# A change to a kernel

A Trainium2 kernel in Tile. Each change is traced through the code before it is run; then its result is given, and at the end why.

## The inputs

From the reference program:

~~~python
D_MODEL = 1024
BATCH = 1
SEQ = 256
DEPTH = 1
N_MIXERS = 3
CONF_CONV_WIDTH = 31
POOL_WINDOWS = (2, 4, 8, 16)
POOL_GROUPS = len(POOL_WINDOWS)
POOL_GROUP_DIM = D_MODEL // POOL_GROUPS
SHORT_CONV_WIDTH = 3
FFN_CONV_WIDTH = 3
D_FF = 2816
RMS_EPS = 1e-6
LN_EPS = 1e-5
N_A = (DEPTH + N_MIXERS - 1) // N_MIXERS
N_B = (DEPTH + N_MIXERS - 2) // N_MIXERS
N_C = (DEPTH + N_MIXERS - 3) // N_MIXERS
DEPTH_2 = 2
CHUNK = 64
N_MEM = 256
HEAD_DIM = 64
MIX_WIDTH = (D_MODEL * 3) // 4
N_MIX_HEADS = MIX_WIDTH // HEAD_DIM
MEM_WIDTH = D_MODEL - MIX_WIDTH
N_MEM_HEADS = MEM_WIDTH // HEAD_DIM
DECAY_LORA = 64
AAA_LORA = 64
GATE_LORA = 128
Q_BLOCK = 128
N_MIXERS_2 = 2
N_RWKV = (DEPTH_2 + 1) // 2
N_SB = DEPTH_2 // 2
ALPHA = (2 * DEPTH_2) ** 0.25
BETA = (8 * DEPTH_2) ** -0.25
LNX_EPS = 64e-5
RWKV_SHIFT = 3 * MIX_WIDTH + DECAY_LORA + AAA_LORA + GATE_LORA
RWKV_IN = RWKV_SHIFT + MEM_WIDTH
SB_IN = 3 * MIX_WIDTH + MEM_WIDTH
_drawn_inputs = setup_inputs
def setup_inputs(seed=0):
    out = dict(first_inputs(seed))
    for name, value in second_inputs(seed + 1).items():
        if name != "x":
            out[name + "_2"] = value
    return out
def setup_inputs(seed=0):
    import zlib
    import numpy as np
    out = dict(_drawn_inputs(seed))
    spreads = {}
    factors = {'norm_pre_mix': 3.3,
     'norm_post_mix': 3.123,
     'norm_post_ffn': 3.879,
     'a_pw1_b': 7.69,
     'a_dw_b': 4.049,
     'a_ln_g': 2.985,
     'a_ln_b': 8.0,
     'a_pw2_b': 5.195,
     'f_dw_b': 6.976,
     'rwkv_w_up_2': 8.0,
     'rwkv_k_k_2': 4.919,
     'rwkv_k_a_2': 2.982,
     'rwkv_lnx_g_2': 8.0,
     'rwkv_lnx_b_2': 8.0}
    for name, (base, spread) in spreads.items():
        noise = np.random.default_rng([zlib.crc32(name.encode()), seed]).standard_normal(out[name].shape)
        drawn = base * np.exp(spread * noise) if base else spread * noise
        out[name] = __import__('jax').numpy.asarray(drawn.astype(out[name].dtype))
    for name, factor in factors.items():
        out[name] = (out[name] * factor).astype(out[name].dtype)
    return out
~~~

## The kernel

This version passes the check below. Parts that the changes do not touch are left out, as marked.

~~~python
from contextlib import ExitStack
import numpy as np
import concourse.bass as bass
import concourse.tile as tile
from concourse import mybir
F32 = mybir.dt.float32
F32R = mybir.dt.float32r
AF = mybir.ActivationFunctionType
ALU = mybir.AluOpType
AX = mybir.AxisListType
PSUM = bass.MemoryType.PSUM
P = 128
T = 256
KD = 8
NF = 22
HD = 64
NP = 6
CW = 31
UNIT = 1024
# ... lines 20 to 27 left out
CONV_ORDER = [4, 5, 0, 1, 2, 3, 6, 7]
# ... lines 29 to 33 left out
ALPHA = 4.0 ** 0.25
RMS_EPS = 1e-6
LN_EPS = 1e-5
# ... lines 37 to 89 left out
def lay_out(inp, parts=ALL):
# ... lines 91 to 102 left out
    def square(w, first=0):
# ... lines 104 to 139 left out
    for i in range(2):
        for n in (1, 2):
# ... lines 142 to 146 left out
            if n == 1 and i == 1 and "sb" in parts:
                sb = inp["sb_w_in_2"][0]
# ... lines 149 to 160 left out
class Stream:
# ... lines 162 to 168 left out
        self.raw, self.parts = {}, {}
# ... lines 170 to 172 left out
            t = b.wraw.tile([P, 2 * UNIT], F32, name="wraw", tag="wraw")
# ... lines 174 to 177 left out
        for _ in range(self.n_split, upto):
# ... lines 179 to 184 left out
    def split_hi(self):
        b = self.b
        i, h = divmod(self.n_split + len(self.half), 2)
        if i >= len(self.chunks):
            return
        self.load(i + 1)
        raw = self.raw[i][:, h * UNIT:(h + 1) * UNIT]
        hi = b.whi.tile([P, UNIT], F32R, name="whi", tag="whi")
        b.nc.scalar.copy(out=hi, in_=raw)
        self.half.append((raw, hi))
    def split_lo(self):
        if not self.half:
            return
        b = self.b
        raw, hi = self.half.pop(0)
        lo = b.wlo.tile([P, UNIT], F32R, name="wlo", tag="wlo")
        b.nc.vector.tensor_tensor(out=lo, in0=raw, in1=hi.bitcast(F32), op=ALU.subtract)
        self.parts[self.n_split] = (hi, lo)
        self.n_split += 1
        if self.n_split % 2 == 0:
            i = self.n_split // 2 - 1
            self.raw.pop(i)
            self.load(i + 1 + b.RAW)
    def take(self, ahead=True):
        u = self.n_use
        self.split(u + 1 + (self.b.LEAD if ahead else 0))
        self.n_use += 1
        return self.parts.pop(u)
class Builder:
    RAW = 3
# ... lines 215 to 221 stand in the diff
        self.npool = 0
        e = ctx.enter_context
        self.const = e(tc.tile_pool(name="const", bufs=1))
        self.wraw = e(tc.tile_pool(name="wraw", bufs=self.RAW))
        self.whi = e(tc.tile_pool(name="whi", bufs=self.LEAD + 3))
        self.wlo = e(tc.tile_pool(name="wlo", bufs=self.LEAD + 2))
        self.act = e(tc.tile_pool(name="act", bufs=1))
        self.ps_gu = e(tc.tile_pool(name="ps_gu", bufs=2, space=PSUM))
        self.xr = self.act.tile([P, KD, T], F32, name="xr")
        self.open_x()
        self.ys = self.act.tile([P, KD, 2, T], F32, name="ys")
        self.fillers = None
        self.bg = []
        self.pre = None
    def mark(self, name):
        pass
    def open_x(self):
# ... lines 239 to 246 stand in the diff
    def k(self, name):
        if name == "ident":
            return self.head[:, HEAD:]
        o, n = COFF[name]
        return self.cst[:, o:o + n]
    def pool(self, name, space=None, bufs=1, **kw):
        if space is not None:
            kw["space"] = space
        self.npool += 1
        return self.tc.tile_pool(name=f"{name}{self.npool}", bufs=bufs, reuse_waits="tile", **kw)
    def enter_dense(self, tmp=True):
        self.dense = ExitStack()
        self.ps_st = self.dense.enter_context(self.pool("ps_st", PSUM))
        self.ps_acc = self.dense.enter_context(self.pool("ps_acc", PSUM))
        if tmp:
            self.open_tmp()
    def open_tmp(self):
        self.tmp = self.dense.enter_context(self.pool("tmp", None, 2, side="right"))
    def leave_dense(self):
        self.dense.close()
    def gu_tile(self):
        return self.ps_gu.tile([P, 2, T], F32, name="gu", tag="gu")
    def acc_tile(self, i):
        return self.ps_acc.tile([P, 2, T], F32, name=f"acc{i}", tag=f"acc{i}")
# ... lines 271 to 277 left out
        for _ in range(n):
# ... lines 279 to 285 left out
        ps = self.gu_tile()
        for _ in range(n):
# ... lines 288 to 294 left out
    def mm_lo(self, out, wl, x, start):
        self.nc.tensor.matmul(out, lhsT=wl, rhs=x[:, 0, :], start=start, stop=False,
                              skip_group_check=True)
    def mm3(self, out, wh, wl, x, start, stop):
        mm = self.nc.tensor.matmul
        mm(out, lhsT=wh, rhs=x[:, 0, :], start=start, stop=False, skip_group_check=True)
        mm(out, lhsT=wh, rhs=x[:, 1, :], start=False, stop=False, skip_group_check=True)
        self.mm_lo(out, wl, x, False)
    def mm_wide(self, bank, wh, wl, x, start, stop):
        self.mm_lo(bank[:, 0, :], wl, x, start)
        self.nc.tensor.matmul(bank, lhsT=wh, rhs=x, start=False, stop=stop, skip_group_check=True)
    def gemm_out(self, ps, x):
        for _ in self.gemm_out_parts(ps, x):
            pass
    def gemm_out_parts(self, ps, x):
        wh, wl = self.stream.take()
        for k in range(KD):
            c = slice(k * P, k * P + P)
            self.mm3(ps, wh[:, c], wl[:, c], x[:, k], k == 0, k == KD - 1)
            if k % 2 and k < KD - 1:
                yield 0.66, 1.1 if k == 1 else 0.0, 0.0
    def gemm_wide(self, bank, x):
        wh, wl = self.stream.take()
        for k in range(KD):
# ... lines 319 to 324 stand in the diff
            c = slice(k * P, k * P + P)
            for q in range(3):
                for i, (wh, wl) in enumerate(ws):
# ... lines 328 to 333 stand in the diff
            c = slice(k * P, k * P + P)
            for bank, (_, wl) in zip(banks, ws):
                self.mm_lo(bank[:, 0, :], wl[:, c], x[:, k], k == 0)
            for bank, (wh, _) in zip(banks, ws):
                self.nc.tensor.matmul(bank, lhsT=wh[:, c], rhs=x[:, k], start=False, stop=k == KD - 1,
                                      skip_group_check=True)
    def gemm_tok(self, ps, x, u):
        mm = self.nc.tensor.matmul
        wh, wl = self.stream.take()
        for m in range(4):
            k = 4 * u + m
            c = slice(m * T, m * T + T)
            for i in range(2):
                t = slice(i * P, i * P + P)
                mm(ps[:, i, :], lhsT=x[:, k, 0, t], rhs=wh[:, c], start=k == 0 and i == 0, stop=False,
                   skip_group_check=True)
                mm(ps[:, i, :], lhsT=x[:, k, 0, t], rhs=wl[:, c], start=False, stop=False,
                   skip_group_check=True)
                mm(ps[:, i, :], lhsT=x[:, k, 1, t], rhs=wh[:, c], start=False, stop=k == KD - 1,
                   skip_group_check=True)
            yield
    def gemm_acc(self, acc, x, first):
        for _ in self.gemm_acc_parts(acc, x, first):
            pass
    def gemm_acc_parts(self, acc, x, first):
        wh, wl = self.stream.take()
        for o in range(KD):
            c = slice(o * P, o * P + P)
# ... lines 362 to 368 stand in the diff
                     i == self.NT - 1)
        ws = [self.stream.take(False) for _ in range(2)]
        n = self.NT - 1
        for i0, i1 in ((0, n), (n, n + 1)):
            for b in range(2):
                for i in range(i0, i1):
                    for o in range(2):
                        tile(ws[b], b, o, i)
                if b == 0:
                    self.stream.split_hi()
        self.stream.split_hi()
        self.stream.split_lo()
# ... lines 381 to 387 stand in the diff
        ws = [self.stream.take(False) for _ in range(2)]
        self.stream.split_hi()
        for k in (4, 6, 5, 7):
            b, o = divmod(k, 2)
            for i in range(self.NT):
# ... lines 393 to 399 stand in the diff
                st.sum(4, 5, "dve")
                st.sum(6, 7, "dve")
                st.sum(5, 6, None)
# ... lines 403 to 409 stand in the diff
            for i in range(KD - self.NT):
# ... lines 411 to 466 stand in the diff
            self.stream.split_lo()
        unit(0, 0, 6)
        parts = st.finish_parts(eps, func)
        next(parts)
        unit(0, 6, 8)
# ... lines 472 to 497 stand in the diff
        self.nc.scalar.copy(out=hi, in_=src)
        self.nc.vector.tensor_tensor(out=lo, in0=src, in1=hi.bitcast(F32), op=ALU.subtract)
    def setup(self):
        nc = self.nc
        c = self.const
        first = "first" in self.parts
        x = self.xr.rearrange("p k t -> p (k t)")
        if first:
# ... lines 506 to 514 left out
        if first:
# ... lines 516 to 523 left out
        self.preload(AF.Silu if first else AF.Sqrt)
# ... lines 525 to 537 left out
    def ln_out(self, bc, g, b):
# ... lines 539 to 547 left out
        for i, (k0, k1) in enumerate(groups):
            norm(i, 1)
            for k in range(k0, k1):
                nc.scalar.activation(out=(self.xr if self.last else self.xh)[:, k, :],
                                     in_=self.ys[:, k, 0, :], func=AF.Identity,
                                     scale=g[:, k:k + 1], bias=b[:, k:k + 1])
# ... lines 554 to 564 left out
    def rms_scale(self, bc, src, pairs=None):
        nc = self.nc
        for k0, k1 in pairs or self.apply_tiles():
# ... lines 568 to 583 left out
    def mod_load(self, n):
        for i in range(self.n_mod, min(self.n_mod + n, 48)):
            raw = self.modp.tile([P, UNIT], F32, name="mraw", tag="mraw")
# ... lines 587 to 598 left out
    def open_memory(self):
# ... lines 600 to 602 left out
        mp = self.memp.enter_context(self.pool("memp"))
# ... lines 604 to 614 left out
        self.nc.scalar.copy(out=self.memk, in_=self.mem_ps[0])
        self.nc.scalar.copy(out=self.memv, in_=self.mem_ps[1])
# ... lines 617 to 624 left out
    def ffn(self, conv, st, on_tile, li=None):
        self.mark("ffn")
        with self.pool("ffn") as self.fp:
# ... lines 628 to 637 left out
            def banks(j):
# ... lines 639 to 649 left out
            first = [banks(n), banks(n + 1)]
            (self.gemm_outs if conv else self.gemm_wides)(first[0] + first[1], self.xx)
            for j, bk in enumerate(first):
# ... lines 653 to 655 left out
            for j in range(n + 2, NF):
                bk = banks(j)
                for o in range(2):
                    if conv:
                        self.gemm_out(bk[0][:, o, :], self.xx)
                    else:
                        self.gemm_wide(bk[o], self.xx)
                    advance()
                gate(j, bk)
            self.mark("down")
            self.preload(AF.Sqrt)
            if li is not None:
                self.raw_gains(li)
            i = 0
            for o in range(KD):
                acc = self.acc_tile(o % 4)
                for j in range(NF):
                    if i % 8 == 0:
                        wh, wl = self.stream.take()
                    c = slice(i % 8 * P, i % 8 * P + P)
                    self.mm_wide(acc, wh[:, c], wl[:, c], hs[j], j == 0, j == NF - 1)
                    i += 1
                    if o == 0 and j in (4, 8):
                        advance()
# ... lines 680 to 686 stand in the diff
    def wide_gate(self, banks, j, hh, hl):
        nc = self.nc
        lows = self.fp.tile([P, 2, T], F32, name="lows", tag="lows", bufs=2)
        gs = self.fp.tile([P, 2, T], F32, name="gs", tag="gs", bufs=2)
        g, u = gs[:, 0, :], gs[:, 1, :]
        nc.scalar.copy(out=lows[:, 0, :], in_=banks[0][:, 1, :])
        nc.vector.tensor_tensor(out=g, in0=banks[0][:, 0, :], in1=lows[:, 0, :], op=ALU.add)
        nc.scalar.copy(out=lows[:, 1, :], in_=banks[1][:, 1, :])
        nc.scalar.activation(out=g, in_=g, func=AF.Silu)
        yield
        nc.vector.tensor_tensor(out=u, in0=banks[1][:, 0, :], in1=lows[:, 1, :], op=ALU.add)
        nc.vector.tensor_tensor(out=u, in0=u, in1=g, op=ALU.mult)
        nc.scalar.copy(out=hh, in_=u)
        yield
        nc.vector.tensor_tensor(out=hl, in0=u, in1=hh.bitcast(F32), op=ALU.subtract)
    def pre_gate(self, pre, hh, hl):
        nc = self.nc
        g, u = pre
        nc.scalar.activation(out=g, in_=g, func=AF.Silu)
        yield
        nc.vector.tensor_tensor(out=u, in0=u, in1=g, op=ALU.mult)
        nc.scalar.copy(out=hh, in_=u)
        yield
        nc.vector.tensor_tensor(out=hl, in0=u, in1=hh.bitcast(F32), op=ALU.subtract)
    def conv_gate(self, banks, j, hh, hl):
        nc = self.nc
        gu, = banks
        sg, h = u = [self.fp.tile([P, T], F32, name=f"u{i}", tag=f"u{i}", bufs=2) for i in range(2)]
        for i in range(2):
            f = j + i * NF
            nc.scalar.activation(out=u[i], in_=gu[:, i, :], func=AF.Identity,
                                 scale=self.vec("f_dw_w", 2 * 2 * NF + f), bias=self.vec("f_dw_b", f))
# ... lines 719 to 727 left out
        nc.scalar.copy(out=hh, in_=h)
# ... lines 729 to 740 left out
    def pointwise_conv(self, cp):
# ... lines 742 to 754 left out
        for h, ps in enumerate(rows):
# ... lines 756 to 763 left out
        def add(i, j, n):
            nc.vector.tensor_tensor(out=sq[:, i:i + n, :], in0=sq[:, i:i + n, :], in1=sq[:, j:j + n, :],
                                    op=ALU.add)
        for h, ps in enumerate(rows):
# ... lines 768 to 771 left out
        st, bc = (self.ps_st.tile([P, 2, T], F32, name=nm, tag=nm) for nm in ("st", "bc"))
# ... lines 773 to 799 left out
        nc.scalar.copy(out=rms, in_=bc[:, 0, :])
# ... lines 801 to 808 left out
        bias = self.const.tile([P, 2, KD], F32, name="sbias")
# ... lines 810 to 813 left out
        order = CONV_ORDER
        npe, ndv = N_PE_CONV, KD - N_PE_CONV
        first = [j for j in order if j >= ndv]
        banks = [self.acc_tile(i) for i in range(4)] + [self.gu_tile(), self.gu_tile()] + [
            self.ps_st.tile([P, 2, T], F32, name=nm, tag=nm) for nm in ("st", "bc")]
# ... lines 819 to 871 left out
        st = Norm(self, True)
# ... lines 873 to 891 left out
            def first():
                nc.vector.tensor_scalar(out=y, in0=ups[j][:, 0:T], scalar1=self.vec("a_dw_w", j),
                                        scalar2=self.vec("a_dw_b", j), op0=ALU.mult, op1=ALU.add)
# ... lines 895 to 924 left out
        slot = sum(c for c, _ in self.bg) / (4 * npe)
# ... lines 926 to 952 left out
    def pointwise_out(self, st, later):
# ... lines 954 to 956 left out
        for _ in range(CV[1]):
            self.stream.split_lo()
        bc = st.finish(LN_EPS, AF.Silu, False)
# ... lines 960 to 967 left out
        for i, (k0, k1) in enumerate(groups):
            norm(i, 1)
            for k in range(k0, k1):
                nc.scalar.activation(out=self.ys[:, k, 0, :], in_=self.ys[:, k, 0, :], func=AF.Silu,
                                     scale=self.vec("a_ln_g", k), bias=self.vec("a_ln_b", k))
# ... lines 973 to 978 left out
        st = Norm(self, False)
        def on_tiles(k0, k1, ps):
# ... lines 981 to 996 left out
        bc = st.finish(RMS_EPS, None, fill=fill[:2])
        st = Norm(self, False)
        for k0, k1 in self.rms_scale(bc, self.ys[:, :, 0, :]):
# ... lines 1000 to 1002 left out
        bc = st.finish(RMS_EPS, AF.Silu, fill=fill[2:])
        for k0, k1 in self.rms_scale(bc, self.xr):
# ... lines 1005 to 1011 left out
    def conv_ffn(self):
        nc = self.nc
        self.mod_later(20, 24)
        st = Norm(self, False, 1)
# ... lines 1016 to 1025 left out
        self.mark("ffn norm")
        bc = st.finish(RMS_EPS, AF.Silu)
        for k0, k1 in self.rms_scale(bc, self.ys[:, :, 0, :]):
            self.rms_add(k0, k1, gg)
            self.split_act(self.xh[:, k0:k1, :], self.xl[:, k0:k1, :], self.xr[:, k0:k1, :])
    def residual(self, scale):
        def on_tiles(k0, k1, ps):
            self.nc.vector.scalar_tensor_tensor(out=self.ys[:, k0:k1, 0, :], in0=self.xr[:, k0:k1, :],
                                                scalar=scale, in1=ps, op0=ALU.mult, op1=ALU.add)
        return on_tiles
    def ln_end(self, st, eps, li, func):
        bc = st.finish(eps, func)
        self.ln_out(bc, self.vec("ln_g_2", li * 8, 8), self.vec("ln_b_2", li * 8, 8))
    def swiglu_ln(self, li, func):
        st = Norm(self, True, 1)
        def on_tile(k, ps):
            y = self.ys[:, k, 0, :]
            self.nc.vector.scalar_tensor_tensor(out=y, in0=self.xr[:, k, :], scalar=2 * ALPHA,
                                                in1=ps[:, 1, :], op0=ALU.mult, op1=ALU.add)
            self.nc.vector.tensor_tensor(out=y, in0=ps[:, 0, :], in1=y, op=ALU.add)
        self.last = li == 5
        self.ffn(False, st, on_tile, None if self.last else li)
        self.mark("ffn norm")
# ... lines 1049 to 1066 stand in the diff
    def build(self):
        nc = self.nc
        self.need_mem = "rwkv" in self.parts or "sb" in self.parts
        self.last = False
        self.stream = Stream(self, self.chunks())
        with self.tc.manual_schedule():
            self.mark("setup")
            if "first" in self.parts:
                with self.pool("modp", None, 5) as self.modp:
# ... lines 1076 to 1083 left out
                    self.enter_dense()
                    self.conformer()
                    self.conv_ffn()
            else:
                self.setup()
                self.stream.load(self.RAW)
                self.enter_dense()
                self.open_memory()
                self.pump(1000)
                self.close_memory()
# ... lines 1094 to 1109 stand in the diff
            self.xpool.close()
class Norm:
    def __init__(self, b, mean, late=2):
        self.b, self.mean, self.late, self.n = b, mean, late, 0
        self.q = 0 if mean else 1
        self.sums = {}
        self.rest = []
    def square(self, k0, k1, src=None):
        b = self.b
        y = b.ys[:, k0:k1, 0, :] if src is None else src
        b.nc.scalar.activation(out=b.ys[:, k0:k1, 1, :], in_=y, func=AF.Square)
    def sum(self, k0, k1, eng):
        b, q = self.b, self.q
        for k in range(k0, k1):
            t = b.ys[:, k]
            self.n += 1
            if eng is None or self.n > KD - self.late:
# ... lines 1127 to 1129 left out
            else:
                prev, out = self.sums[eng]
                if out is None:
                    out = b.tmp.tile([P, 2, T], F32, name="nsum", tag=f"nsum{len(self.sums)}", bufs=1)
# ... lines 1134 to 1136 left out
    def add(self, k0, k1, src=None, eng="pool"):
        self.square(k0, k1, src)
        self.sum(k0, k1, eng)
# ... lines 1140 to 1143 left out
    def finish(self, eps, func, ahead=True, fill=(0, 0)):
        b = self.b
        parts = self.finish_parts(eps, func)
# ... lines 1147 to 1150 left out
        bc = next(parts)
        b.fill(fill[1], b.WARM)
        return bc
    def finish_parts(self, eps, func):
        b, nc = self.b, self.b.nc
        assert self.n == KD
        st = b.ps_st.tile([P, 2, 2], F32, name="st", tag="st")
# ... lines 1158 to 1182 left out
        bc = b.ps_st.tile([P, 2, T], F32, name="bc", tag="bc")
# ... lines 1184 to 1191 left out
class Mixer:
# ... lines 1193 to 1199 left out
    def ps(self):
        return self.pr.tile([P, 512], F32, name="r", tag="r")
    def acquire(self, *names):
        while not all(self.free[n] for n in names):
# ... lines 1204 to 1209 left out
    def add(self, gen, prio=1):
        self.tasks.append([prio, self.now, gen])
        self.tasks.sort(key=lambda t: t[0])
# ... lines 1213 to 1222 left out
    def weave(self, main):
# ... lines 1224 to 1226 left out
        while self.tasks:
            order = list(self.tasks)
# ... lines 1229 to 1256 left out
    def mem_attention(self, tl, spot):
        nc, b, mp = self.nc, self.b, self.mp
# ... lines 1259 to 1261 left out
        for h in range(2):
# ... lines 1263 to 1273 left out
            for a in range(2):
                nc.scalar.activation(out=ex[a], in_=sc[:, a, :], func=AF.Exp, scale=0.125,
                                     bias=nmx[:, a:a + 1], accum_out=sm[:, a:a + 1])
# ... lines 1277 to 1288 left out
            for m in range(2):
                nc.scalar.copy(out=pt[m], in_=tp[:, m, :])
# ... lines 1291 to 1296 left out
            nc.scalar.copy(out=spot[r, :], in_=out[r, :])
# ... lines 1298 to 1300 left out
    def mem_tile(self, name):
        return self.mp.tile([P, T], F32, name=name)
    def mem_done(self, tl, spot):
        pass
    def mem_split(self):
        b = self.b
        for tl in range(2):
            b.split_act(b.xh[:, 6 + tl, :], b.xl[:, 6 + tl, :], self.mem_out[tl])
class Rwkv(Mixer):
    FILL = 0.22
    def ps(self):
        self.n_ps += 1
        return (self.pr, self.po)[self.n_ps % 2].tile([P, 512], F32, name="r", tag="r")
    def run(self, li):
        b = self.b
# ... lines 1316 to 1321 stand in the diff
                    self.weave(self.project())
# ... lines 1323 to 1329 stand in the diff
        t = mp.tile([P, n], F32, name="rst", bufs=2)
        nc.scalar.activation(out=t, in_=x, func=AF.Ln)
        nc.scalar.activation(out=y, in_=t, func=AF.Exp, scale=-0.5)
        yield
# ... lines 1334 to 1337 left out
    def shifted(self, z, ps, mu):
        nc, b = self.nc, self.b
        nc.scalar.activation(out=z, in_=ps, func=AF.Copy, scale=self.omm[:, mu:mu + 1])
        nc.vector.scalar_tensor_tensor(out=z[:, 1:], in0=ps[:, :T - 1], scalar=b.vec("rwkv_mu_2", mu),
# ... lines 1342 to 1367 stand in the diff
        self.decays = {}
        self.add(self.lora(lora, dwa), 3)
        self.add(self.decay(), 1)
# ... lines 1371 to 1378 stand in the diff
            if n < 2:
                gu = early[n]
            else:
                gu = b.gu_tile()
                yield from b.gemm_out_parts(gu[:, 0, :], b.xx)
                yield 0.66, 0.0, 0.0
                yield from b.gemm_out_parts(gu[:, 1, :], b.xx)
            for q in range(2):
                self.shifted(z[:, q, :], gu[:, q, :], first + q)
            if first >= NP:
# ... lines 1389 to 1392 left out
        for g in range(3):
            gv = b.gu_tile()
            yield from b.gemm_out_parts(gv[:, 0, :], b.xx)
            yield 0.66, 0.0, 0.0
            yield from b.gemm_out_parts(gv[:, 1, :], b.xx)
            while self.n_prep <= g:
                yield
            if g == 2:
                self.late = gv
                continue
            for q in range(2):
                self.shifted(self.aa[:, 2 * g + q, :], gv[:, q, :], 12 + 2 * g + q)
            yield 0.66, 0.8, 0.0
    def lora(self, lora, dwa):
        nc, b = self.nc, self.b
        yield 0.0, 0.0, 3.0
        for g in range(3):
            for r, dst, bias in ((slice(0, HD), self.sgw, "rwkv_w0_2"),
                                 (slice(HD, P), self.aa, "rwkv_a0_2")):
                for p in (2 * g, 2 * g + 1):
# ... lines 1413 to 1415 left out
                    nc.scalar.activation(out=dst[:, p, :], in_=ps, func=AF.Sigmoid,
                                         bias=b.vec(bias, p))
# ... lines 1418 to 1423 left out
        ps = self.ps()
# ... lines 1425 to 1456 left out
    def prepare(self, g, zk):
        nc, b, work, ch = self.nc, self.b, self.work, self.ch
        tt = nc.vector.tensor_tensor
        pairs = (2 * g, 2 * g + 1)
        sq = work("sqk", [2, T], 3)
        for q in range(2):
            nc.scalar.activation(out=sq[:, q, :], in_=zk[:, q, :], func=AF.Square,
                                 scale=b.vec("rwkv_k_k_2", pairs[q]))
# ... lines 1465 to 1479 left out
        for q in range(2):
            nc.scalar.activation(out=k2[:, q, :], in_=a2[:, q, :], func=AF.Identity,
                                 scale=b.vec("rwkv_k_a_2", pairs[q]),
                                 bias=self.omka[:, pairs[q]:pairs[q] + 1])
# ... lines 1484 to 1503 left out
        tt(out=ar[:, :, 0, 1:], in0=ch(kk)[:, :, 1:], in1=ar[:, :, 1, :HD - 1], op=ALU.mult)
        tt(out=ar[:, :, 1, :], in0=ch(zr), in1=ar[:, :, 1, :], op=ALU.mult)
        yield 0.0, 1.4, 0.0
        tt(out=kk, in0=kk, in1=a2, op=ALU.mult)
# ... lines 1508 to 1521 left out
        nc.scalar.copy(out=self.sgw[:, 2 * g:2 * g + 2, :].rearrange("p a t -> p (a t)"), in_=bp)
# ... lines 1523 to 1526 left out
        live = list(range(len(gens)))
# ... lines 1528 to 1550 left out
    def bank(self):
        if not self.scanning:
            return self.ps()
        return self.pr.tile([P, 512], F32, name="r", tag="r")
# ... lines 1555 to 1587 left out
        tt = nc.vector.tensor_tensor
# ... lines 1589 to 1615 left out
        tt(out=zo, in0=zo, in1=Y[:, :, 0:HD // 2], op=ALU.add)
# ... lines 1617 to 1632 left out
                def low(t):
                    return t.rearrange("p i (a z s) -> p i a z s", z=2, s=s)[:, :, :, 0, :]
# ... lines 1635 to 1652 left out
            xs = self.mp.tile([P, 2, HD], F32, name="xs", bufs=3)
# ... lines 1654 to 1702 left out
    def groups(self):
        nc, b = self.nc, self.b
        mm = nc.tensor.matmul
        tt = nc.vector.tensor_tensor
        R = range(3)
        def tiles(name, shape, n=3):
            return [self.mp.tile([P] + shape, F32, name=name, bufs=n) for _ in range(n)]
# ... lines 1710 to 1734 left out
        nc.scalar.copy(out=os_[0], in_=op[0])
        nc.vector.tensor_copy(out=os_[1], in_=op[1])
        nc.scalar.copy(out=os_[2], in_=op[2])
# ... lines 1738 to 1740 left out
        acc = [b.acc_tile(i) for i in range(4)]
        self.ps = lambda: b.gu_tile().rearrange("p a t -> p (a t)")
# ... lines 1743 to 1766 left out
        def scale(g):
            rb = self.expand(e[g])
            gate[g] = b.ps_st.tile([P, 2, T], F32, name="gate", tag=("st", "bc")[g % 2])
            for q in range(2):
                p = 2 * g + q
                mm(gate[g][:, q, :], lhsT=self.lora_g[:, p * P:p * P + P], rhs=self.dg, start=True,
                   stop=True, skip_group_check=True)
            tt(out=os_[g], in0=os_[g], in1=rb, op=ALU.mult)
        def affine(g):
# ... lines 1776 to 1779 left out
            tt(out=os_[g], in0=os_[g], in1=gate[g], op=ALU.mult)
            nc.scalar.copy(out=b.xh[:, 2 * g:2 * g + 2, :], in_=os_[g])
        def low_part(g):
            k = slice(2 * g, 2 * g + 2)
            tt(out=b.xl[:, k, :], in0=os_[g], in1=b.xh[:, k, :].bitcast(F32), op=ALU.subtract)
        scale(0)
        scale(1)
        affine(0)
        scale(2)
# ... lines 1789 to 1795 left out
        return acc
class StickBreaking(Mixer):
    def run(self, li):
        b = self.b
        self.x = {}
        with b.pool("mix") as self.mp, b.pool("ps_z", PSUM, 4) as self.pz, \
                b.pool("ps_r", PSUM, 2) as self.pr:
            self.weave(self.project())
            b.dense = ExitStack()
# ... lines 1805 to 1812 stand in the diff
            return self.b.gu_tile().rearrange("p a t -> p (a t)")
        return self.pr.tile([P, 512], F32, name="r", tag="r")
    def tile(self, shape, dtype, name, tag):
        t = self.pz.tile([P, 512], dtype, name=name, tag="z")
        return t[:, :shape[1] * shape[2]].rearrange("p (a t) -> p a t", a=shape[1])
    def project(self):
        nc, b, mp = self.nc, self.b, self.mp
        sbc = mp.tile([P, 640], F32, name="sbc")
        nc.scalar.dma_start(out=sbc, in_=b.dr["consts_sb"])
        b.exp_and_log()
        self.sbk = {n: sbc[:, COFF[n][0]:sum(COFF[n])] for n, _ in CONSTS_SB}
        self.negones = mp.tile([P, P], F32, name="negones")
        nc.gpsimd.memset(self.negones, -1.0)
        ys = b.ys.rearrange("p k a t -> p (k a) t")
        self.V = ys[:, 0:6].rearrange("p (a f) t -> p a (f t)", a=2)
        self.os = ys[:, 6:12]
        self.mq = ys[:, 14:16]
        self.qk, self.n_val = {}, 0
        pre, b.pre = b.pre, None
# ... lines 1832 to 1844 stand in the diff
                yield from self.pair(i)
                continue
            gu = b.gu_tile()
            for u in range(2):
                list(b.gemm_tok(gu, b.xx, u))
                if u:
                    nc.scalar.copy(out=self.V[:, :, i * T:i * T + T], in_=gu)
                    self.n_val += 1
                yield 2.6, 1.1, 0.0
    def pair(self, p):
        b = self.b
        gu = b.gu_tile()
        yield from b.gemm_out_parts(gu[:, 0, :], b.xx)
        yield 0.66, 0.0, 0.0
        yield from b.gemm_out_parts(gu[:, 1, :], b.xx)
        self.queries(p, [gu[:, i, :] for i in range(2)])
        yield 0.66, 0.0, 0.0
    def queries(self, p, gu):
        nc, mp = self.nc, self.mp
        q = mp.tile([P, T], F32, name="q", bufs=3)
        k = mp.tile([P, T], F32, name="k", bufs=3)
        nc.scalar.mul(out=q, in_=gu[0], mul=0.125)
        nc.scalar.copy(out=k, in_=gu[1])
        self.qk[p] = (q, k)
# ... lines 1869 to 1875 left out
    def products(self):
# ... lines 1877 to 1879 left out
        self.acc = [p.tile([P, 2, T], F32, name="acc", tag=t)
# ... lines 1881 to 1932 left out
    def attend(self, z, e):
# ... lines 1934 to 1940 left out
        nc.vector.scalar_tensor_tensor(out=e, in0=z, scalar=0.0, in1=self.sbk["bias"], op0=ALU.min,
                                       op1=ALU.add)
        nc.scalar.activation(out=e, in_=e, func=AF.Exp)
    def values(self, p, prev):
# ... lines 1945 to 1955 left out
        nc.scalar.copy(out=self.os[:, p, :], in_=o)
        yield 1.3, 0.4, 0.6
        self.operand(p, self.os[:, p, :])
def build_kernel(tc, dr, out, parts=ALL):
    with ExitStack() as ctx:
        Builder(ctx, tc, dr, out, parts).build()
def kernel(**inputs):
# ... lines 1963 to 1969 stand in the diff
    with tile.TileContext(nc) as tc:
        build_kernel(tc, dr, out)
    r = run_bass_kernel_spmd(nc, [{f"in_{k}": a for k, a in arrays.items()}], core_ids=[0])
    y = r.results[0]["out"]
    y = y.reshape(P, KD, T).transpose(2, 1, 0).reshape(1, T, KD * P)
    return np.ascontiguousarray(y)
~~~

## The check

Each version is built for the chip and then run in the instruction-level simulator with its race detector on. The run must end, and the outputs must be finite and agree with the reference within bounds. A version can fail by a data race, a semaphore race, a deadlock, NaN or inf, wrong values, a read of memory that it has not written, or a refusal by the build. The simulator fills memory that was never written with NaN and refuses most reads of bytes that still belong to an earlier tile. Tile gives a tile its slot at its first write; tiles of one tag take their slots in the order in which the code first writes them, while other ready work may be reordered; a deadlock over slots is found when the kernel is built.

## Change 1, to the kernel above

~~~diff
--- before.py
+++ after.py
@@ -215,7 +215,7 @@
     LEAD = 4
     NT = 4
     WARM = 6
-    WARM0 = 12
+    WARM0 = 6
     def __init__(self, ctx, tc, dr, out, parts):
         self.tc, self.nc, self.dr, self.out = tc, tc.nc, dr, out
         self.parts = parts
@@ -239,8 +239,17 @@
         self.xpool = ExitStack()
         xp = self.xpool.enter_context(self.pool("x", side="right"))
         self.xx = xp.tile([P, KD, 2, T], F32R, name="xx")
-        self.zz = xp.tile([P, KD, 2, T + 2], F32R, name="zz")
         self.xh, self.xl = self.xx[:, :, 0, :], self.xx[:, :, 1, :]
+    def open_ahead(self):
+        self.ahead = ExitStack()
+        ap = self.ahead.enter_context(self.pool("ahead", side="right"))
+        self.zz = ap.tile([P, KD, 2, T + 2], F32R, name="zz")
+        self.pres = [ap.tile([P, T], F32, name=f"pre{i}") for i in range(4)]
+        self.rstd = ap.tile([P, T], F32, name="rstd")
+        self.shift = [ap.tile([P, T], F32, name=f"shift{i}") for i in range(2)]
+        self.wgb = [ap.tile([P, 2], F32, name=f"wgb{i}") for i in range(4)]
+    def close_ahead(self):
+        self.ahead.close()
     def vec(self, name, i=0, n=1):
         o = VOFF[name] + i
         return (self.head if o < HEAD else self.vecs)[:, o:o + n]
@@ -319,6 +328,9 @@
             c = slice(k * P, k * P + P)
             self.mm_wide(bank, wh[:, c], wl[:, c], x[:, k], k == 0, k == KD - 1)
     def gemm_outs(self, banks, x):
+        for _ in self.gemm_outs_parts(banks, x):
+            pass
+    def gemm_outs_parts(self, banks, x):
         mm = self.nc.tensor.matmul
         ws = [self.stream.take() for _ in range(2 * len(banks))]
         for k in range(KD):
@@ -328,6 +340,7 @@
                     mm(banks[i // 2][:, i % 2, :], lhsT=(wh, wl, wh)[q][:, c],
                        rhs=x[:, k, (0, 0, 1)[q], :], start=k == 0 and q == 0 and i % 2 == 0,
                        stop=k == KD - 1 and q == 2, skip_group_check=True)
+            yield 0.71 * len(banks), 0.0, 0.0
     def gemm_wides(self, banks, x):
         ws = [self.stream.take() for _ in banks]
         for k in range(KD):
@@ -362,7 +375,7 @@
             self.mm3(acc[o // 2][:, o % 2, :], wh[:, c], wl[:, c], x, first and o % 2 == 0, False)
             if o % 2:
                 yield 0.66, 0.0, 0.0
-    def gemm_tail(self, acc, xs, st, on_tiles, li=None):
+    def gemm_tail(self, acc, xs, st, on_tiles):
         def tile(w, b, o, i):
             c = slice((2 * i + o) * P, (2 * i + o) * P + P)
             self.mm3(acc[b][:, o, :], w[0][:, c], w[1][:, c], xs[i], False,
@@ -381,7 +394,6 @@
         for b in range(2):
             on_tiles(2 * b, 2 * b + 2, acc[b])
             st.square(2 * b, 2 * b + 2)
-            self.raw_operand(2 * b, 2 * b + 2, li)
             st.sum(2 * b, 2 * b + 2, "pool")
             if b == 0:
                 self.stream.split_lo()
@@ -393,7 +405,6 @@
                 tile(ws[b - 2], b, o, i)
             on_tiles(k, k + 1, acc[b][:, o:o + 1, :])
             st.square(k, k + 1)
-            self.raw_operand(k, k + 1, li)
             if k == 4:
                 self.stream.split_lo()
             elif k == 5:
@@ -403,7 +414,7 @@
                 st.merge()
         st.sum(7, 8, None)
         self.stream.split_lo()
-    def gemm_square(self, st, on_tiles, acc=None, x=None, li=None):
+    def gemm_square(self, st, on_tiles, acc=None, x=None):
         if acc is None:
             acc = [self.acc_tile(i) for i in range(4)]
             x = [self.xx[:, i] for i in range(KD)]
@@ -411,56 +422,53 @@
                 self.gemm_acc(acc, x.pop(0), i == 0)
                 if i in PUMPS:
                     self.pump(PUMPS[i])
-        self.gemm_tail(acc, x, st, on_tiles, li)
+        self.gemm_tail(acc, x, st, on_tiles)
     def ln_cols(self, li):
         return self.vec("ln_g_2", li * 8, 8), self.vec("ln_b_2", li * 8, 8)
     def raw_gains(self, li):
         for i, v in enumerate(self.ln_cols(li)):
             self.split_act(self.zz[:, :, 0, T + i], self.zz[:, :, 1, T + i], v)
-    def raw_operand(self, k0, k1, li):
-        if li is None:
-            return
-        g, _ = self.ln_cols(li)
-        for k in range(k0, k1):
-            y, zh, zl = self.ys[:, k, 0, :], self.zz[:, k, 0, :T], self.zz[:, k, 1, :T]
-            self.nc.scalar.activation(out=zh, in_=y, func=AF.Copy, scale=g[:, k:k + 1])
-            self.nc.vector.scalar_tensor_tensor(out=zl, in0=y, scalar=g[:, k:k + 1], in1=zh.bitcast(F32),
-                                                op0=ALU.mult, op1=ALU.subtract)
-    def ln_ahead(self, st, eps, li, func, banks):
+    def raw_operand(self, k, li):
+        g = self.ln_cols(li)[0][:, k:k + 1]
+        y, zh, zl = self.ys[:, k, 0, :], self.zz[:, k, 0, :T], self.zz[:, k, 1, :T]
+        self.nc.scalar.activation(out=zh, in_=y, func=AF.Copy, scale=g)
+        self.nc.vector.scalar_tensor_tensor(out=zl, in0=y, scalar=g, in1=zh.bitcast(F32), op0=ALU.mult,
+                                            op1=ALU.subtract)
+    def ln_ahead(self, st, eps, li, func):
         nc = self.nc
+        tt = nc.vector.tensor_tensor
         g, b = self.ln_cols(li)
         ws = [self.stream.take(False) for _ in range(4)]
-        order = (0, 1, 2, 3, 4, 6, 5, 7)
-        pre = [self.ys[:, i, 1, :] for i in range(4)]
-        rstd, tmp = self.ys[:, 4, 1, :], [self.ys[:, i, 1, :] for i in (6, 5)]
-        wgb = self.tmp.tile([P, 4, 2], F32, name="wgb", tag="wgb")
+        banks = [t.rearrange("p a t -> p (a t)")[:, :T + 2]
+                 for t in (self.gu_tile(), self.gu_tile(), self.acc_tile(0), self.acc_tile(1))]
+        pre, rstd = self.pres, self.rstd
         def unit(i, k0, k1):
             wh, wl = ws[i]
-            for j in range(k0, k1):
-                k = order[j]
+            for k in range(k0, k1):
                 c = slice(k * P, k * P + P)
-                self.mm3(banks[i], wh[:, c], wl[:, c], self.zz[:, k], j == 0, j == KD - 1)
-        def correct(i):
-            t = tmp[i % 2]
-            nc.scalar.copy(out=wgb[:, i, :], in_=banks[i][:, T:T + 2])
-            nc.scalar.activation(out=t, in_=bc[:, 1, :], func=AF.Identity, scale=wgb[:, i, 0:1],
-                                 bias=wgb[:, i, 1:2])
-            nc.vector.tensor_tensor(out=pre[i], in0=banks[i][:, :T], in1=rstd, op=ALU.mult)
-            nc.vector.tensor_tensor(out=pre[i], in0=pre[i], in1=t, op=ALU.add)
-        def apply(k0, k1):
-            y, x = self.ys[:, k0:k1, 0, :], self.xr[:, k0:k1, :]
+                self.mm3(banks[i], wh[:, c], wl[:, c], self.zz[:, k], k == 0, k == KD - 1)
+        def shift(i):
+            w, t = self.wgb[i], self.shift[i % 2]
+            nc.scalar.copy(out=w, in_=banks[i][:, T:T + 2])
+            nc.scalar.activation(out=t, in_=bc[:, 1, :], func=AF.Identity, scale=w[:, 0:1], bias=w[:, 1:2])
+        def scale(i):
+            tt(out=pre[i], in0=banks[i][:, :T], in1=rstd, op=ALU.mult)
+        def add(i):
+            tt(out=pre[i], in0=pre[i], in1=self.shift[i % 2], op=ALU.add)
+        def normal(k0, k1):
+            y = self.ys[:, k0:k1, 0, :]
             for q in range(2):
-                nc.vector.tensor_tensor(out=y, in0=y, in1=bc[:, q:q + 1, :].to_broadcast([P, k1 - k0, T]),
-                                        op=ALU.add if q else ALU.mult)
+                tt(out=y, in0=y, in1=bc[:, q:q + 1, :].to_broadcast([P, k1 - k0, T]),
+                   op=ALU.add if q else ALU.mult)
             for k in range(k0, k1):
                 nc.scalar.activation(out=self.xh[:, k, :], in_=self.ys[:, k, 0, :], func=AF.Identity,
                                      scale=g[:, k:k + 1], bias=b[:, k:k + 1])
-                e = nc.vector if k < 2 else nc.gpsimd
-                e.tensor_scalar(out=self.xr[:, k, :], in0=self.ys[:, k, 0, :], scalar1=g[:, k:k + 1],
-                                scalar2=b[:, k:k + 1], op0=ALU.mult, op1=ALU.add)
+                (nc.vector if k < 2 else nc.gpsimd).tensor_scalar(
+                    out=self.xr[:, k, :], in0=self.ys[:, k, 0, :], scalar1=g[:, k:k + 1],
+                    scalar2=b[:, k:k + 1], op0=ALU.mult, op1=ALU.add)
         def low(k0, k1):
-            nc.vector.tensor_tensor(out=self.xl[:, k0:k1, :], in0=self.xr[:, k0:k1, :],
-                                    in1=self.xh[:, k0:k1, :].bitcast(F32), op=ALU.subtract)
+            tt(out=self.xl[:, k0:k1, :], in0=self.xr[:, k0:k1, :],
+               in1=self.xh[:, k0:k1, :].bitcast(F32), op=ALU.subtract)
         for _ in range(2):
             self.stream.split_hi()
         for _ in range(2):
@@ -472,26 +480,34 @@
         unit(1, 0, 3)
         bc = next(parts)
         unit(1, 3, 8)
-        self.stream.split_hi()
-        self.stream.split_lo()
-        nc.scalar.copy(out=rstd, in_=bc[:, 0, :])
-        apply(0, 1)
-        low(0, 1)
-        correct(0)
         unit(2, 0, 8)
         unit(3, 0, 8)
-        correct(1)
-        apply(1, 2)
+        nc.scalar.copy(out=rstd, in_=bc[:, 0, :])
+        normal(0, 1)
+        shift(0)
+        scale(0)
+        low(0, 1)
+        add(0)
+        for _ in range(2):
+            self.stream.split_hi()
+        for _ in range(2):
+            self.stream.split_lo()
+        normal(1, 2)
+        shift(1)
+        scale(1)
         low(1, 2)
-        self.stream.split_hi()
-        apply(2, 4)
-        self.stream.split_lo()
+        add(1)
+        normal(2, 4)
+        shift(2)
+        normal(4, 6)
         low(2, 4)
-        apply(4, 6)
-        correct(2)
+        scale(2)
+        add(2)
+        shift(3)
+        normal(6, 8)
         low(4, 6)
-        apply(6, 8)
-        correct(3)
+        scale(3)
+        add(3)
         low(6, 8)
         self.pre = pre
     def split_act(self, hi, lo, src):
@@ -680,7 +696,7 @@
                 on_tile(o, acc)
                 st.square(o, o + 1)
                 if li is not None:
-                    self.raw_operand(o, o + 1, li)
+                    self.raw_operand(o, li)
                 st.sum(o, o + 1, "pool")
                 if o < KD - 1:
                     self.pump(3.0)
@@ -1049,18 +1065,14 @@
         if self.last:
             self.ln_end(st, 4 * LN_EPS, li, func)
         else:
-            self.ln_ahead(st, 4 * LN_EPS, li, func, self.raw_banks(self.acc_tile))
-    def mixer_ln(self, li, acc, x, bank):
+            self.ln_ahead(st, 4 * LN_EPS, li, func)
+    def mixer_ln(self, li, acc, x):
         st = Norm(self, True)
         self.preload(AF.Sqrt)
         self.mark("wout")
-        self.raw_gains(li)
-        self.gemm_square(st, self.residual(ALPHA), acc, x, li)
+        self.gemm_square(st, self.residual(ALPHA), acc, x)
         self.mark("mix norm")
-        self.ln_ahead(st, LN_EPS, li, AF.Silu, self.raw_banks(bank))
-    def raw_banks(self, bank):
-        return [t.rearrange("p a t -> p (a t)")[:, :T + 2]
-                for t in (self.gu_tile(), self.gu_tile(), bank(0), bank(1))]
+        self.ln_end(st, LN_EPS, li, AF.Silu)
     def chunks(self):
         w = self.dr["w"]
         return [w[i] for i in range(w.shape[0])]
@@ -1094,16 +1106,17 @@
                 for b in range(4):
                     self.split_act(self.xh[:, 2 * b:2 * b + 2, :], self.xl[:, 2 * b:2 * b + 2, :],
                                    self.xr[:, 2 * b:2 * b + 2, :])
-            for layer in range(2):
-                mix = ("rwkv", "sb")[layer]
-                if f"ffn{1 + 2 * layer}" in self.parts:
-                    self.swiglu_ln(3 * layer, None if layer else AF.Sigmoid)
-                if mix in self.parts:
+            for li in range(6):
+                if li in (1, 4):
                     self.leave_dense()
-                    self.mark(mix)
-                    (StickBreaking if layer else Rwkv)(self).run(3 * layer + 1)
-                if f"ffn{2 + 2 * layer}" in self.parts:
-                    self.swiglu_ln(3 * layer + 2, AF.Silu)
+                    self.mark("mixer")
+                    (StickBreaking if li == 4 else Rwkv)(self).run(li)
+                    continue
+                if li in (0, 2):
+                    self.leave_dense()
+                    self.open_ahead()
+                    self.enter_dense()
+                self.swiglu_ln(li, (AF.Sigmoid, None, AF.Silu, None)[li] if li < 4 else AF.Silu)
             self.leave_dense()
             if not self.last:
                 nc.sync.dma_start(out=self.out, in_=self.xr.rearrange("p k t -> p (k t)"))
@@ -1316,6 +1329,7 @@
         self.n_ps = 0
         self.ready, self.grams = {}, set()
         with b.pool("keep") as self.keep:
+            self.first()
             with ExitStack() as self.psum:
                 self.pr, self.po = (self.psum.enter_context(b.pool(n, PSUM, 3)) for n in ("ps_r", "ps_o"))
                 with b.pool("mix") as self.mp:
@@ -1323,7 +1337,7 @@
                 with b.pool("mix") as self.mp:
                     acc = self.groups()
             b.open_tmp()
-            b.mixer_ln(li, acc, [b.xx[:, k] for k in range(2, NP)], b.acc_tile)
+            b.mixer_ln(li, acc, [b.xx[:, k] for k in range(2, NP)])
     def rsqrt(self, x, n):
         nc, mp = self.nc, self.mp
         y = mp.tile([P, n], F32, name="rsy", bufs=2)
@@ -1342,26 +1356,30 @@
                                        in1=z[:, 1:], op0=ALU.mult, op1=ALU.add)
     def work(self, name, shape, bufs=1, tag=None):
         return self.mp.tile([P] + shape, F32, name=name, tag=tag or name, bufs=bufs)
-    def project(self):
-        nc, b, mp = self.nc, self.b, self.mp
+    def first(self):
+        nc, b = self.nc, self.b
         self.omm = self.keep.tile([P, 20], F32, name="omm")
         nc.vector.tensor_scalar(out=self.omm, in0=b.vec("rwkv_mu_2", 0, 20), scalar1=-1.0,
                                 scalar2=1.0, op0=ALU.mult, op1=ALU.add)
+        ys = b.ys.rearrange("p k a t -> p (k a) t")
+        self.sgw, self.aa, self.dwa, self.dg = ys[:, 0:NP], ys[:, NP:2 * NP], ys[:, 12], ys[:, 13]
+        self.mq = ys[:, 14:16]
+        pre, b.pre = b.pre, None
+        self.shifted(self.dwa, pre[0], 18)
+        self.shifted(self.dg, pre[1], 19)
+        for i in range(2):
+            nc.scalar.copy(out=self.mq[:, i, :], in_=pre[2 + i])
+        b.close_ahead()
+    def project(self):
+        nc, b, mp = self.nc, self.b, self.mp
         self.omka = mp.tile([P, NP], F32, name="omka")
         nc.vector.tensor_scalar(out=self.omka, in0=b.vec("rwkv_k_a_2", 0, NP), scalar1=-1.0,
                                 scalar2=1.0, op0=ALU.mult, op1=ALU.add)
-        ys = b.ys.rearrange("p k a t -> p (k a) t")
+        dwa = self.dwa
         lora = self.work("lora", [768])
         nc.scalar.dma_start(out=lora, in_=b.dr["lora"][:, :768])
         self.lora_g = self.keep.tile([P, 768], F32, name="lora_g")
         nc.scalar.dma_start(out=self.lora_g, in_=b.dr["lora"][:, 768:])
-        self.sgw, self.aa, dwa, self.dg = ys[:, 0:NP], ys[:, NP:2 * NP], ys[:, 12], ys[:, 13]
-        self.mq = ys[:, 14:16]
-        pre, b.pre = b.pre, None
-        self.shifted(dwa, pre[0], 18)
-        self.shifted(self.dg, pre[1], 19)
-        for i in range(2):
-            nc.scalar.copy(out=self.mq[:, i, :], in_=pre[2 + i])
         nc.scalar.activation(out=dwa[:HD], in_=dwa[:HD], func=AF.Tanh)
         nc.scalar.activation(out=self.dg, in_=self.dg, func=AF.Sigmoid)
         self.n_lora, self.n_prep = 0, 0
@@ -1371,8 +1389,8 @@
         for tl, spot in enumerate((dwa, self.mq[:, 0, :])):
             self.add(self.mem_attention(tl, spot), 4)
         self.zr = {}
-        early = [b.gu_tile() for _ in range(2)]
-        b.gemm_outs(early, b.xx)
+        early = [self.ps().rearrange("p (a t) -> p a t", a=2) for _ in range(2)]
+        yield from b.gemm_outs_parts(early, b.xx)
         for n, (name, g) in enumerate(RWKV_PAIRS):
             first = RWKV_FIRST[name] + 2 * g
             z = self.work(name, [2, T], 3)
@@ -1805,8 +1823,7 @@
             b.ps_st = self
             with b.dense:
                 b.open_tmp()
-                b.mixer_ln(li, self.acc, [self.x[k] for k in range(2, NP)], lambda i: self.pr.tile(
-                    [P, 2, T], F32, name="raw", tag="r"))
+                b.mixer_ln(li, self.acc, [self.x[k] for k in range(2, NP)])
         b.enter_dense()
     def ps(self):
         if self.main_done:
@@ -1832,13 +1849,14 @@
         for i in range(2):
             nc.scalar.copy(out=self.mq[:, i, :], in_=pre[i])
         self.queries(0, pre[2:])
-        early = [b.gu_tile() for _ in range(2)]
-        b.gemm_outs(early, b.xx)
-        for n in range(2):
-            self.queries(n + 1, [early[n][:, i, :] for i in range(2)])
+        b.close_ahead()
         self.add(self.attention(), 1)
         for tl in range(2):
             self.add(self.mem_attention(tl, ys[:, 12 + tl]), SB_MEM)
+        early = [b.gu_tile() for _ in range(2)]
+        yield from b.gemm_outs_parts(early, b.xx)
+        for n in range(2):
+            self.queries(n + 1, [early[n][:, i, :] for i in range(2)])
         self.mem_go = True
         for kind, i in SB_ORDER[2:]:
             if kind == "p":
@@ -1963,7 +1981,7 @@
     import concourse.bacc as bacc
     from concourse.bass_utils import run_bass_kernel_spmd
     arrays = lay_out({k: np.asarray(v) for k, v in inputs.items()})
-    nc = bacc.Bacc("TRN2", target_bir_lowering=False, num_devices=1, dynamic_dma_scratch_size=1024)
+    nc = bacc.Bacc("TRN2", target_bir_lowering=False, num_devices=1)
     dr = {k: nc.dram_tensor(f"in_{k}", a.shape, mybir.dt.from_np(a.dtype), kind="ExternalInput").ap()
           for k, a in arrays.items()}
     out = nc.dram_tensor("out", (P, KD * T), F32, kind="ExternalOutput").ap()
~~~

### Trace

1. The diff, in order.
 - `WARM0` 12→6: only a filler count.
 - `open_x` loses `zz`. `open_ahead` makes a right-side pool with `zz`, `pre0..3`, `rstd`, `shift0..1`, `wgb0..3`.
 - `gemm_outs` becomes a wrapper over the generator `gemm_outs_parts`, which yields after each k.
 - `gemm_tail`, `gemm_square` and `mixer_ln` lose `li` and the raw operand; `mixer_ln` now ends in `ln_end`.
 - `ln_ahead` takes 2 gu and 2 acc banks itself, uses the new tiles and is reordered.
 - `build` becomes a loop over six `li`, with `open_ahead` at 0 and 2.
 - `Rwkv.first` consumes `pre` and closes the pool. Its `early` moves from gu to `self.ps()` and the gemm yields.
 - `StickBreaking.project` closes the pool and adds its tasks before a yielding `early` gemm.
 - `dynamic_dma_scratch_size=1024` is dropped.

2. Pool nesting. Right side: `x`, then `ahead`, then `tmp`. `leave_dense` closes `tmp` before `open_ahead` and before each mixer, so `close_ahead` always pops the top. Opened at 0, closed in Rwkv (li 1); opened at 2, kept for 3, closed in StickBreaking (li 4). At li 5, `self.last` passes `None`, so `zz` is not touched. Nesting holds.

3. Are the functions and order kept? The old calls were Sigmoid (0), Silu (2), None (3), Silu (5). The new tuple gives index 0 Sigmoid, 2 Silu, 3 None, and li 5 Silu. Same.

4. `ln_ahead` data. `zz[:, k]` is written for k = 0..7 by `raw_operand(o, li)` and columns T, T+1 by `raw_gains`, all before `unit`. `shift(2)` rewrites `shift[0]` after `add(0)`, and `shift(3)` rewrites `shift[1]` after `add(1)`. Each `scale(i)` precedes `add(i)`. `rstd` is copied before `scale(0)`. `pres` no longer sit in `ys[:, i, 1, :]`, so `first()` writing `ys[:, 12]` to `ys[:, 15]` cannot overwrite what it reads. `omm` is written first. Tile orders the accesses to the `bc` bank. Closed.

5. Do the weights still line up after a mixer? `ln_ahead` took four units that the next FFN skipped. With `pre` None the FFN's `gemm_wides` takes four units, as it does at li 0. The stream order is unchanged as far as the printed lines show.

6. SBUF. The default scratch is 16 KiB, 15 KiB more than before, leaving 208 KiB by the Trainium skill's SBUF page. For Rwkv's `mix` pools `zz` (8·2·258·4 = 16512 B) goes, which pays for it. In the FFN phase the growth is 15 KiB plus about 7 KiB of new tiles. Printed parts: xr 8, ys 16, xx 16, wraw 24, whi 28, wlo 24, zz 16.1, the rest of ahead about 7.1, lows and gs 8 KiB: about 147 KiB. The sizes of `hs`, `vecs`, `head`, `cst`, `memk` and `memv` are on lines left out, so the total cannot be formed; 22 tiles of 2 KiB would add 44. A risk, not a finding.

7. PSUM. Rwkv: pr 3 + po 3 + gu 2 = 8 banks. `early` holds one bank of each of pr and po, leaving two in each to the tasks. Both are written at k=0, before the first yield. StickBreaking: pz 4 + pr 2 + gu 2 = 8; `early` holds both gu slots across eight yields. Would anything else want a gu slot there? `ps()` uses pr until `main_done`. A filler takes `gu_tile()`, but whether `weave` calls it in StickBreaking is on lines left out.

8. Weight slots during the yielding gemm. `ws = [self.stream.take() for _ in range(2 * len(banks))]` makes four takes with `ahead=True`. Let the first unit be u. After `ln_ahead` (4 taken, 2+2 split further) the units up to u+3 are split. The takes ask for `split(u+5)`, `split(u+6)`, `split(u+7)`, `split(u+8)`. So the units u..u+7 get hi and lo tiles, unless the unseen body of `split` caps it. Slots: `whi` has LEAD+3 = 7, `wlo` has LEAD+2 = 6. The lo of u+6 needs the slot of lo u, and the hi of u+7 needs the slot of hi u. Both free only when the matmuls of unit u at k=7 have read them.

9. What did that cost before? The old `gemm_outs` issued all eight k without a break. The stuck `tensor_tensor` on VectorE and `scalar.copy` on ScalarE waited, but PE needed only units u..u+3, already split, and ran to k=7. The overcommit was harmless. By contrast `ln_ahead` uses `take(False)` and two explicit splits: 4+2 = 6 lo, exactly the six slots.

10. What now? After k=0 the generator yields and `weave` may run other tasks; seven such gaps lie before k=7. `build` runs all of this under `self.tc.manual_schedule()`, so each engine, ScalarE, VectorE and PE included, issues its instructions in the order in which the kernel wrote them. Any task's ScalarE or VectorE instruction emitted in a gap queues behind the stuck split. Any task's matmul that needs that result sits on the PE queue ahead of the k=7 matmuls. Then PE waits for VectorE, VectorE waits for lo u, and lo u waits for PE: a cycle.

11. Do such matmuls exist in the gaps? StickBreaking: `self.add(self.attention(), 1)` now precedes the gemm. `queries(0)` is already emitted, so the first scores can go at once; `attend` uses `nc.vector.scalar_tensor_tensor` and an Exp, and the products that consume `e` are PE work, but whether they come in the gaps is on lines left out. Rwkv: `lora`, `decay` and two `mem_attention` tasks are queued; `mem_attention` runs scores, Exp, then transposes into `tp`, but whether it can start in the gaps is on lines left out. The eight slices declare 0.71·2 = 1.42 each, about 11.4 in all, against task steps declared near 1 to 3. A second-stage PE instruction in that window is likely. The exact rule in `weave` is left out, so it is not certain.

12. Could the stuck split be emitted later? `take` calls `split` at once, before any matmul of the gemm, so the splits precede every gap in queue order. The list comprehension closes that escape.

13. Weighing. Dataflow, nesting and order of the new tiles close. Three risks remain: the split overcommit crossed with interleaved tasks, the FFN space sum, and a filler wanting gu in StickBreaking. The first rests on printed slot counts and needs only one dependent matmul in a gap; the unseen parts include `split`'s body and `weave`. The forecast is a deadlock, met over the `wlo`/`whi` slots in a mixer's early gemm, with a pass still quite possible.

Verdict before the run: it deadlocks (chance of passing: 45 in 100).

### Result

The version deadlocked.

~~~text
DeadlockException: Deadlock detected!
Tile whi_6110 (needed by I-6111, InstTensorCopy from kernel.py::193) is waiting for a slot of tag 'whi' (without tag= or offset=, a tile's tag is its name) of pool 'whi' (bufs=7); all of that tag's slots are held by whi_5846, whi_5878, whi_5880, whi_6018, whi_6020, whi_6100, whi_6104.
Tile wlo_6112 (needed by I-6113, InstTensorTensor from kernel.py::201) is waiting for a slot of tag 'wlo' (without tag= or offset=, a tile's tag is its name) of pool 'wlo' (bufs=6); all of that tag's slots are held by wlo_5882, wlo_5884, wlo_6022, wlo_6024, wlo_6102, wlo_6106.
Tile wraw_6118 (needed by I-6119, InstDMACopy from kernel.py::174) is waiting for a slot of tag 'wraw' (without tag= or offset=, a tile's tag is its name) of pool 'wraw' (bufs=3); all of that tag's slots are held by wraw_5886, wraw_6026, wraw_6108.
Tile r_6204 (needed by I-6205, InstMatmult from kernel.py::1432) is waiting for a slot of tag 'r' (without tag= or offset=, a tile's tag is its name) of pool 'ps_o16' (bufs=3); all of that tag's slots are held by r_6098, r_6168, r_6186.
If the tiles on a line above must be live at the same time, raise bufs= for their tag or give some of them another tag.
  line 1988, in kernel: with tile.TileContext(nc) as tc:
~~~

## Trying a fix

Steps 8 to 10 found it: `whi_6110` is the hi of u+7 and `wlo_6112` the lo of u+6. The ready `wlo` tiles fill six slots, and PE stands at `r_6204`, whose `ps_o16` slots likely wait for readers behind I-6111 and I-6113. The four takes must stop at six units.

~~~diff
--- before.py
+++ after.py
@@ -333,5 +333,5 @@
     def gemm_outs_parts(self, banks, x):
         mm = self.nc.tensor.matmul
-        ws = [self.stream.take() for _ in range(2 * len(banks))]
+        ws = [self.stream.take(i < 2) for i in range(2 * len(banks))]
         for k in range(KD):
             c = slice(k * P, k * P + P)
~~~

The first two takes split up to u+5, six `wlo` and seven `whi` tiles; the last two add none. Later splits come after the k=7 matmuls in every queue, so the cycle opens. Risks: `early` leaves only two `r` slots per pool in Rwkv, a filler may want a `gu` slot in StickBreaking, and left-out lines may split more. A pass is somewhat more likely than not. Chance of passing: 68 in 100.

The patched version passed the check.

The run confirms that limiting the read-ahead to six units is enough, with the yields, the early banks of `self.ps()` and StickBreaking's `gu` banks all kept; no chip ran the patched version. The patch cures the fault for the check and adds no wait. It gives up splitting two further units before the gemm, in the unyielding `gemm_outs` call too, which never needed the limit. The try guessed at the readers of the `ps_o16` slots.

## Why change 1 failed

The message gives the rule that decides the case: a tile waits for a slot when every slot of its tag is held. The gemm's own units give theirs back only after its matmuls at the last k, so a split past the sixth unit must have no PE work before those matmuls that depends, through ScalarE or VectorE, on what is queued behind it. Before the change `gemm_outs` issued all eight k without a break, which kept that true.

On a chip. The build stops while the instructions are being ordered, so no program exists and nothing reaches a chip.

The trace in hindsight. The forecast was right. Step 1 is false on one point: `mixer_ln` keeps `li`, as in `def mixer_ln(self, li, acc, x):`; what it loses is `bank`. Steps 8 to 10 decided it. Step 8's "the hi of u+7 needs the slot of hi u" is right: `whi_6110` is the hi of u+7, and `whi_5846`, the hi of u, holds one of the seven slots. The dependence that the message shows runs through a bank: I-6205 waits for a slot of `ps_o16`, the shortage that step 7 counted ("leaving two in each to the tasks") but did not join to the cycle. Step 11 guessed at `weave`, but the stalled I-6205 is such task work, in Rwkv: line 1432 of the changed file is line 1414 of the printed one, among the left-out lines inside the loop of `lora`. The Sigmoid printed after them reads `ps` on ScalarE; that the tiles `r_6168` and `r_6186` wait for such reads is very likely, not printed. The filler of step 7 and the space sum of step 6 were open risks; the patched version passed with both places unchanged.

To carry over. When a gemm becomes a generator that yields to other tasks, count the weight tiles it requests ahead against their slots, and check whether the tasks' PE work depends on the engines that those requests block, either for its operands or for the emptying of its PSUM banks.
